# A change to a kernel

A Trainium2 kernel in Tile. Each change is traced through the code before it is run; then its result is given, and at the end why.

## The inputs

From the reference program:

~~~python
D_MODEL = 2048
BATCH = 1
SEQ = 512
DEPTH = 1
DEC_BATCH = 8
DEC_SEQ = 4
PAST_LEN = 4096
PAGE_SIZE = 128
MIX_WIDTH = D_MODEL
ATTN_WIDTH = MIX_WIDTH // 2
POOL_WIDTH = MIX_WIDTH - ATTN_WIDTH
HEAD_DIM = 64
N_HEADS_A = ATTN_WIDTH // HEAD_DIM
DILATED_CONFIGS = ((128, 1), (512, 4), (2048, 16))
MAX_WINDOW = max(w for w, _ in DILATED_CONFIGS)
BLOCK = 128
POOL_WINDOWS = (2, 4, 8, 16)
N_POOL_GROUPS = len(POOL_WINDOWS)
POOL_GROUP_DIM = POOL_WIDTH // N_POOL_GROUPS
POOL_STATE = max(POOL_WINDOWS) - 1
NUM_BUCKETS = 32
MAX_DISTANCE = MAX_WINDOW
D_FF = -(-8 * D_MODEL // (3 * 256)) * 256
IN_COLS = 3 * ATTN_WIDTH + POOL_WIDTH
EPS = 1e-6
kernel_name = "hymba_dilated_pool_decoder_step"
_drawn_inputs = setup_inputs
def setup_inputs(seed: int = 0) -> dict:
    key = jax.random.key(seed)
    ks = jax.random.split(key, 16)
    win_cache = min(MAX_WINDOW, PAST_LEN)
    nrm = jax.random.normal
    f32 = jnp.float32
    return {
        "x_prompt": nrm(ks[0], (BATCH, SEQ, D_MODEL), f32),
        "x_sample": nrm(ks[1], (DEC_BATCH, DEC_SEQ, D_MODEL), f32),
        "cache_k": nrm(ks[2], (DEPTH, DEC_BATCH, win_cache, N_HEADS_A, HEAD_DIM), f32),
        "cache_v": nrm(ks[3], (DEPTH, DEC_BATCH, win_cache, N_HEADS_A, HEAD_DIM), f32),
        "state_pool": nrm(ks[4], (DEPTH, DEC_BATCH, POOL_STATE, POOL_WIDTH), f32),
        "rel_bias": 0.5 * nrm(ks[5], (NUM_BUCKETS, N_HEADS_A), f32),
        "norm_mix": 1.0 + 0.05 * nrm(ks[6], (DEPTH, D_MODEL), f32),
        "w_in": nrm(ks[7], (DEPTH, D_MODEL, IN_COLS), f32) * D_MODEL ** -0.5,
        "w_pool": nrm(ks[8], (DEPTH, N_POOL_GROUPS, POOL_GROUP_DIM, POOL_GROUP_DIM), f32) * POOL_GROUP_DIM ** -0.5,
        "pool_scale": 1.0 + 0.05 * nrm(ks[9], (DEPTH, POOL_WIDTH), f32),
        "w_out": nrm(ks[10], (DEPTH, MIX_WIDTH, D_MODEL), f32) * MIX_WIDTH ** -0.5,
        "norm_ffn": 1.0 + 0.05 * nrm(ks[11], (DEPTH, D_MODEL), f32),
        "w_gate": nrm(ks[12], (DEPTH, D_MODEL, D_FF), f32) * D_MODEL ** -0.5,
        "w_up": nrm(ks[13], (DEPTH, D_MODEL, D_FF), f32) * D_MODEL ** -0.5,
        "w_down": nrm(ks[14], (DEPTH, D_FF, D_MODEL), f32) * D_FF ** -0.5,
        "norm_final": 1.0 + 0.05 * nrm(ks[15], (D_MODEL,), f32),
    }
def setup_inputs(seed=0):
    import zlib
    import numpy as np
    out = dict(_drawn_inputs(seed))
    spreads = {}
    factors = {}
    for name, (base, spread) in spreads.items():
        noise = np.random.default_rng([zlib.crc32(name.encode()), seed]).standard_normal(out[name].shape)
        drawn = base * np.exp(spread * noise) if base else spread * noise
        out[name] = __import__('jax').numpy.asarray(drawn.astype(out[name].dtype))
    for name, factor in factors.items():
        out[name] = (out[name] * factor).astype(out[name].dtype)
    return out
~~~

## The kernel

This version passes the check below. Parts that the changes do not touch are left out, as marked.

~~~python
import math
from collections import deque
from contextlib import ExitStack
import numpy as np
import concourse.bass as bass
import concourse.tile as tile
from concourse import mybir
F32 = mybir.dt.float32
F32R = mybir.dt.float32r
AF = mybir.ActivationFunctionType
ALU = mybir.AluOpType
AX = mybir.AxisListType
PSUM = bass.MemoryType.PSUM
DRAM = bass.MemoryType.DRAM
P = 128
DM = 2048
KT = DM // P
SEQ = 512
DB, DT = 8, 4
NS = DB * DT
TOK = SEQ + NS
HALF = TOK // 2
H, DH = 16, 64
FF = 5632
NFF = FF // P
NB = 32
WC = 2048
EPS = 1e-6
NEG = -1.0e30
CONFIGS = ((128, 1), (512, 4), (2048, 16))
POOL_W = (2, 4, 8, 16)
PST = 15
KEYS = [i for i in range(WC - 512) if i % 16 < DT] + list(range(WC - 512, WC))
NK = len(KEYS)
NJ = NK // P
NL = NK + NS
HL = NL // 2
NK1 = HL - NS
PIECE = 2048
U_ORDER = [6, 7, 4, 5, 2, 3, 0, 1]
CHUNK = 11
def bucket(d):
    if d < NB // 2:
        return max(d, 0)
    v = np.log(np.float32(d) / np.float32(NB // 2)) / np.float32(math.log(WC / (NB // 2))) * np.float32(NB // 2)
    return min(NB // 2 + int(v), NB - 1)
def mult(d):
    return sum(1 for w, s in CONFIGS if 0 <= d <= w and d % s == 0)
def split12(x):
    m, e = np.frexp(np.float64(x))
    hi = np.ldexp(np.round(m * 4096) / 4096, e)
    return np.float32(hi), np.float32(np.float64(x) - hi)
def constants():
    c = {}
# ... lines 55 to 87 left out
    c["sel"] = sel
    c["delta"] = (r[:, None] // NB == np.arange(DT)[None]).astype(np.float32)
    vm = (rb[:, None, None] % 4 == np.arange(4)[None, :, None]) & (rl[:, None, None] == np.arange(P)[None, None] // 64)
    c["vmask"] = vm.astype(np.float32)
    c["sel64"] = ((rh * 32 + rb * 4 + rt)[:, None] == np.arange(64)[None]).astype(np.float32)
    c["rcnt"] = np.ascontiguousarray(np.broadcast_to(1.0 / np.arange(1, 17, dtype=np.float32), (P, 16)))
    c["ident"] = np.eye(P, dtype=np.float32)
    return c
class Stream:
    def __init__(self, nc, pool, units, width, ahead_dma, ahead_prep, held):
        self.nc, self.pool, self.units, self.width = nc, pool, units, width
        self.ahead_dma, self.ahead_prep, self.held = ahead_dma, ahead_prep, held
        self.nd = self.np = self.nu = 0
        self.raw, self.parts = {}, {}
    def load(self, upto):
        while self.nd < min(len(self.units), upto):
            ap = self.units[self.nd]
            t = self.pool.tile([P, self.width, P], F32, tag="raw", name="raw", bufs=self.ahead_dma)
            self.nc.sync.dma_start(t[:, :ap.shape[1]], ap)
            self.raw[self.nd] = (t, ap.shape[1])
            self.nd += 1
    def prep(self, upto):
        nc = self.nc
        bufs = self.ahead_prep + self.held
        while self.np < min(len(self.units), upto):
            self.load(self.np + 1)
            t, n = self.raw.pop(self.np)
            hi = self.pool.tile([P, self.width, P], F32R, tag="whi", name="whi", bufs=bufs)
            lo = self.pool.tile([P, self.width, P], F32R, tag="wlo", name="wlo", bufs=bufs)
            nc.scalar.activation(hi[:, :n], t[:, :n], AF.Copy)
            nc.vector.tensor_sub(lo[:, :n], t[:, :n], hi[:, :n].bitcast(F32))
            self.parts[self.np] = (hi, lo, n)
            self.np += 1
    def next(self):
        self.prep(self.nu + 1 + self.ahead_prep)
        self.load(self.np + self.ahead_dma)
        r = self.parts.pop(self.nu)
        self.nu += 1
        return r
def program(ctx, tc, a):
    nc = tc.nc
    ctx.enter_context(tc.manual_schedule())
    def pool(name, side="left", **k):
        return tc.tile_pool(name=name, bufs=1, side=side, **k)
    cst = ctx.enter_context(pool("cst"))
    dr = ctx.enter_context(tc.tile_pool(name="dr", bufs=1, space=DRAM))
    pacc = ctx.enter_context(tc.tile_pool(name="pacc", bufs=1, space=PSUM))
    dma = nc.sync.dma_start
    gains = cst.tile([P, 3, KT], F32, name="gains")
    nc.scalar.dma_start(gains, a["gains"])
    ones = cst.tile([P, P], F32, name="ones")
    nc.gpsimd.memset(ones, 1.0 / DM)
    fd = dr.tile([H, P, 640], F32, name="fd")
    mixd = [dr.tile([P, TOK], F32, name=f"mixd{i}") for i in range(KT)]
    x1d = [dr.tile([P, TOK], F32, name=f"x1d{i}") for i in range(KT)]
    def two(t):
        return t.rearrange("p (a b) -> p a b", a=2)
    def acc_tile():
        return pacc.tile([P, 2, 512], F32, tag="acc", name="acc", bufs=2)
    def mm3(acc, wh, wl, xh, xl, i, kt, start, stop):
        for h in range(2):
            c = slice(h * HALF, (h + 1) * HALF)
            o = acc[:, h, :HALF]
            nc.tensor.matmul(o, wh[:, i, :], xh[:, kt, c], start=start, stop=False)
            nc.tensor.matmul(o, wh[:, i, :], xl[:, kt, c], start=False, stop=False)
            nc.tensor.matmul(o, wl[:, i, :], xh[:, kt, c], start=False, stop=stop)
    def inv_rms(pool, ssum, banks, out):
        v = pool.tile([P, TOK], F32, name="rv", tag="rv")
        s = pool.tile([P, TOK], F32, name="rs", tag="rs")
        for h in range(2):
            c = slice(h * HALF, (h + 1) * HALF)
            nc.tensor.matmul(banks[h][:, :HALF], ones, ssum[:, c], start=True, stop=True)
            nc.vector.tensor_scalar(v[:, c], banks[h][:, :HALF], EPS, None, op0=ALU.add)
        nc.scalar.activation(s, v, AF.Sqrt)
        nc.vector.reciprocal(out, s)
# ... lines 163 to 166 left out
    UW = 4
    NU = KT // UW
# ... lines 169 to 172 left out
    order += [24 + ft for ft in u_order]
    col = lambda w, nt, u: w[nt][:, UW * u:UW * u + UW, :]
    units = []
    for u in range(NU):
        units += [col(a["w_in"], nt, u) for nt in order[:2]]
    for nt in order[2:]:
        units += [col(a["w_in"], nt, u) for u in range(NU)]
    for i in range(KT // 2):
        for nt in (i, i + KT // 2):
            units += [col(a["w_out"], nt, u) for u in range(NU)]
    chunks = [(c, min(CHUNK, NFF - c)) for c in range(0, NFF, CHUNK)]
    pa = ExitStack()
    wpa = ctx.enter_context(pool("wpa"))
    ws = Stream(nc, wpa, units, UW, 4, 3, 2)
    hp_ = pa.enter_context(pool("hp"))
    hH = hp_.tile([P, KT, TOK], F32R, name="hH")
    hL = hp_.tile([P, KT, TOK], F32R, name="hL")
    rinv = hp_.tile([P, TOK], F32, name="rinv")
    ep = pa.enter_context(pool("ep"))
    psx = ExitStack()
    pS = psx.enter_context(tc.tile_pool(name="pS", bufs=1, space=PSUM))
    accq, acck = acc_tile(), acc_tile()
    with pool("st", side="right") as sp:
        rb33 = sp.tile([NB + 1, H], F32, name="rb33")
        nc.gpsimd.memset(rb33, 1.0)
        nc.scalar.dma_start(rb33[:NB], a["rel_bias"])
        c33 = sp.tile([NB + 1, 640], F32, name="c33")
        nc.scalar.dma_start(c33, a["c33"])
        f_sb = ep.tile([H, 640], F32, name="f_sb", tag="pm")
        fps = pS.tile([P, 2, 512], F32, tag="samp", name="fps")
        for i in range(2):
            nc.tensor.matmul(fps[:H, i, :320], rb33, c33[:, 320 * i:320 * i + 320], start=True, stop=True)
        ssum = sp.tile([P, TOK], F32, name="ssum")
        xts = [None] * KT
        def load_x(lo, hi):
            for kt in range(lo, hi):
                xts[kt] = sp.tile([P, TOK], F32, name="xt", tag="xt", bufs=KT)
                dma(xts[kt], a["xT"][kt])
        def norm_step(kt):
            x = xts[kt]
            gcol = gains[:, 0, kt:kt + 1]
            nc.scalar.activation(hH[:, kt, :], x, AF.Copy, scale=gcol)
            nc.vector.scalar_tensor_tensor(hL[:, kt, :], x, gcol, hH[:, kt, :].bitcast(F32), op0=ALU.mult,
                                           op1=ALU.subtract)
        def square_step(kt):
            if kt == 0:
                nc.scalar.activation(ssum, xts[kt], AF.Square)
            else:
                sq = sp.tile([P, TOK], F32, name="sq", tag="sq", bufs=2)
                nc.scalar.activation(sq, xts[kt], AF.Square)
                nc.vector.tensor_add(ssum, ssum, sq)
        load_x(0, 1)
        ws.load(2)
        load_x(1, 4)
        ws.load(4)
        load_x(4, 8)
        ws.load(5)
        load_x(8, KT)
        nc.vector.tensor_copy(f_sb.rearrange("p (a b) -> p a b", a=2), fps[:H, :, :320])
        norm_step(0)
        ws.prep(2)
        norm_step(1)
        for u in range(NU):
            wq, wk = ws.next(), ws.next()
            for i in range(UW):
                kt = UW * u + i
                if kt + 2 < KT:
                    norm_step(kt + 2)
                square_step(kt)
                for acc, w in ((accq, wq), (acck, wk)):
                    mm3(acc, w[0], w[1], hH, hL, i, kt, kt == 0, kt == KT - 1)
        dma(fd, f_sb[:, None, :].to_broadcast([H, P, 640]))
        inv_rms(sp, ssum, [pS.tile([P, 512], F32, tag=t, name="racc") for t in "ST"], rinv)
    ra = ExitStack()
    at = ra.enter_context(pool("at", side="right"))
    pieces = []
    for g in range(4):
        for kh in range(2):
            for bl in range(4):
                pieces.append((a["ck0"] if kh == 0 else a["ck1"])[g, bl])
        for j in range(NJ):
            pieces.append(a["cv"][g, j])
    NBUF = 3
    loaded = deque()
    state = {"n": 0}
    ident = at.tile([P, P], F32, name="ident")
    rb4 = at.tile([P, H], F32, name="rb4")
    delta = at.tile([P, DT], F32, name="delta")
    bohR = at.tile([P, NL], F32R, name="bohR")
    browR = at.tile([16, NL], F32R, name="browR")
    selR = at.tile([16, P], F32R, name="selR")
    vmask = at.tile([P, 4, P], F32, name="vmask")
    sel64 = at.tile([P, 64], F32, name="sel64")
    btH = at.tile([P, 4, P], F32R, name="btH")
    btL = at.tile([P, 4, P], F32R, name="btL")
    qz = [at.tile([P, 2, 160], F32, name=f"qz{i}") for i in range(4)]
    qd = [at.tile([P, 2, 32], F32, name=f"qd{i}") for i in range(4)]
    kn = [at.tile([P, NS], F32, name=f"kn{i}") for i in range(4)]
    vn = [at.tile([P, P], F32, name=f"vn{i}") for i in range(4)]
    pt7 = at.tile([P, P], F32, name="pt7")
    kvp = [None]
    def load_piece():
        n = state["n"]
        if n < len(pieces):
            src = pieces[n]
            t = kvp[0].tile([P, PIECE], F32, tag="kv", name="kv", bufs=NBUF)
            w = src.shape[1] * src.shape[2]
            v = t[:, :w].rearrange("p (c k) -> p c k", c=src.shape[1])
            dma(v, src)
            loaded.append(v)
            state["n"] = n + 1
    def setup_steps():
        for t in qz + qd + vn + [pt7]:
            nc.gpsimd.memset(t, 0.0)
        with pool("tmp", side="right") as tmp:
# ... lines 288 to 291 left out
            boh = tmp.tile([P, NL], F32, name="boh")
            dma(boh, a["boh"])
            brow = tmp.tile([16, NL], F32, name="brow")
            dma(brow, a["brow"])
            sel = tmp.tile([16, P], F32, name="sel")
# ... lines 297 to 300 left out
            rbH = tmp.tile([P, H], F32R, name="rbH")
            rbL = tmp.tile([P, H], F32R, name="rbL")
            nc.scalar.activation(rbH, rb4, AF.Copy)
            nc.vector.tensor_sub(rbL, rb4, rbH.bitcast(F32))
            nc.scalar.activation(bohR, boh, AF.Copy)
            nc.scalar.activation(browR, brow, AF.Copy)
            nc.scalar.activation(selR, sel, AF.Copy)
            yield
            for src, dst in ((rbH, btH), (rbL, btL)):
                for g in range(4):
                    for hpl in range(2):
                        for hl in range(2):
                            h = 4 * g + 2 * hpl + hl
                            o = dst[:, g, hpl * 64:hpl * 64 + 64].rearrange("p (b l t) -> p b l t", b=DB, l=2)[:, :, hl]
                            nc.vector.tensor_scalar(o, delta[:, None, :].to_broadcast([P, DB, DT]),
                                                    src[:, h:h + 1].bitcast(F32), None, op0=ALU.mult)
                    if g % 2:
                        yield
        kvp[0] = ra.enter_context(pool("kvp", side="right"))
        for _ in range(NBUF):
            load_piece()
        yield
    qT, kT, vT, spl = {}, {}, {}, {}
    def q_out(hp, acc):
        qT[hp] = ep.tile([P, TOK], F32, name="qT", tag="tA")
        nc.vector.scalar_tensor_tensor(two(qT[hp]), acc[:, :, :HALF], DH ** -0.5, two(rinv), op0=ALU.mult, op1=ALU.mult)
    def k_out(hp, acc):
        kT[hp] = ep.tile([P, TOK], F32, name="kT", tag="tB")
        nc.vector.tensor_mul(two(kT[hp]), acc[:, :, :HALF], two(rinv))
        dma(a["k"][hp], kT[hp])
    def v_out(hp, acc):
        vT[hp] = at.tile([P, TOK], F32, name="vT", tag="vT", bufs=2)
        nc.vector.tensor_mul(two(vT[hp]), acc[:, :, :HALF], two(rinv))
        dma(a["v"][hp], vT[hp])
    def spread(hp):
# ... lines 336 to 346 left out
        for n, s in (("q", q), ("k", k)):
            hi = at.tile([P, SEQ], F32R, name=n + "h", tag=n + "h")
            lo = at.tile([P, SEQ], F32R, name=n + "l", tag=n + "l")
# ... lines 350 to 353 left out
    def prompt_steps(hp):
# ... lines 355 to 357 left out
        for s in range(2):
            t = at.tile([P, SEQ], F32, name="th", tag=f"th{s}")
            dma(t, bass.AP(tensor=fd.tensor, offset=fd.offset + (2 * hp + s) * P * 640 + 127, ap=[[639, P], [1, SEQ]]))
            th.append(t)
        pt = pS.tile([P, 4, P], F32, tag="T", name="tps")
        for j in range(4):
            nc.tensor.transpose(pt[:, j], v[:, j * P:(j + 1) * P], ident)
        vtok = at.tile([P, 4, P], F32, name="vtok", tag="vtok")
        nc.vector.tensor_copy(vtok, pt)
        yield
        pt = pS.tile([P, 4, P], F32, tag="T", name="tps")
# ... lines 369 to 371 left out
        ptt = [at.tile([P, 3, SEQ], F32, name="ptt", tag=f"ptt{s}") for s in range(2)]
        probs, sms = {}, {}
        def scores(n):
# ... lines 375 to 378 left out
            ps = pS.tile([P, 512], F32, tag="S", name="S")
# ... lines 380 to 383 left out
            prob = at.tile([P, SEQ], F32, name="prob", tag="prob", bufs=3)
            sm = at.tile([P, 4], F32, name="sm", tag="sm", bufs=4)
# ... lines 386 to 390 left out
        def scaled(n):
            w = (n // 2 + 1) * P
            sm = sms.pop(n)
            nc.vector.reciprocal(sm[:, 3:4], sm[:, 2:3])
            nc.vector.tensor_scalar(probs[n][:, :w], probs[n][:, :w], sm[:, 3:4], None, op0=ALU.mult)
        def turned(n):
            i, s = divmod(n, 2)
            prob = probs.pop(n)
            pt = pS.tile([P, 4, P], F32, tag="T", name="tps")
            for j in range(i + 1):
                nc.tensor.transpose(pt[:, j], prob[:, j * P:(j + 1) * P], ident)
            m = min(i + 1, 3)
            nc.vector.tensor_copy(ptt[s][:, :m, i * P:(i + 1) * P], pt[:, :m])
            if i == 3:
                nc.scalar.activation(ptt[s][:, 1, :P], pt[:, 3], AF.Copy)
# ... lines 406 to 413 left out
        po = pS.tile([P, 512], F32, tag="S", name="O")
# ... lines 415 to 421 left out
        m = at.tile([P, SEQ], F32, name="mp", tag="mp")
# ... lines 423 to 425 left out
    def sample_steps(g):
        ps = pS.tile([P, 2, 512], F32, tag="samp", name="SS")
# ... lines 428 to 447 left out
        sm = at.tile([P, 4], F32, name="sm", tag="sms", bufs=2)
        prob = at.tile([P, NL], F32, name="sprob", tag="sprob")
# ... lines 450 to 457 left out
        ptr = at.tile([P, NJ, P], F32, name="ptr", tag="ptr")
        for half in range(2):
            pt = pS.tile([P, 4, P], F32, tag="T", name="tps")
# ... lines 461 to 472 left out
        pot = pS.tile([P, 2, 512], F32, tag="samp", name="SO")
# ... lines 474 to 487 left out
        vm = at.tile([P, 4, P], F32, name="vm", tag="vm")
# ... lines 489 to 492 left out
        m = at.tile([P, 64], F32, name="ms", tag="ms")
# ... lines 494 to 498 left out
    PAD = 16
    psc = ep.tile([P, 8], F32, name="psc")
    rcnt = ep.tile([P, 16], F32, name="rcnt")
    def u_out(ft, acc):
        g, w = ft // 2, POOL_W[ft // 2]
        st = ep.tile([P, DB, PST], F32, name="st", tag="st")
        dma(st, a["state"][:, ft])
        u = ep.tile([P, PAD + TOK], F32, name="u", tag="tA")
# ... lines 507 to 510 left out
        uc = ep.tile([P, DB, PST + DT], F32, name="uc", tag="uc")
# ... lines 512 to 515 left out
        z = ep.tile([P, TOK], F32, name="z", tag="tB")
        cur, sh, lvl = u, 1, 0
        while sh < w:
            lo = PAD - (w - 2 * sh)
            nxt = ep.tile([P, PAD + SEQ], F32, name="ps", tag=f"ps{lvl % 2}")
# ... lines 521 to 528 left out
        cur, sh, lvl = uc, 1, 0
        while sh < w:
            lo = PST - (w - 2 * sh)
            nxt = ep.tile([P, DB, PST + DT], F32, name="ss", tag=f"ss{lvl % 2}")
            nc.vector.tensor_add(nxt[:, :, lo:], cur[:, :, lo:], cur[:, :, lo - sh:PST + DT - sh])
            cur, sh, lvl = nxt, 2 * sh, lvl + 1
        nc.vector.scalar_tensor_tensor(z[:, SEQ:].rearrange("p (b t) -> p b t", b=DB), cur[:, :, PST:], 1.0 / w,
                                       uc[:, :, PST:], op0=ALU.mult, op1=ALU.subtract)
        yield
        if ft % 2 == 0:
            zH[g] = ep.tile([P, 2, TOK], F32R, name="zH", tag="zH")
            zL[g] = ep.tile([P, 2, TOK], F32R, name="zL", tag="zL")
        nc.scalar.activation(zH[g][:, ft % 2], z, AF.Copy)
        nc.vector.tensor_sub(zL[g][:, ft % 2], z, zH[g][:, ft % 2].bitcast(F32))
    wpp = {}
    def pool_weights(g):
        raw = ep.tile([P, 2, 256], F32, name="wpr", tag="wpr")
        dma(raw, a["w_pool"][:, g])
        wH = ep.tile([P, 2, 256], F32R, name="wpH", tag="wpH")
        wL = ep.tile([P, 2, 256], F32R, name="wpL", tag="wpL")
        nc.scalar.activation(wH, raw, AF.Copy)
        nc.vector.tensor_sub(wL, raw, wH.bitcast(F32))
        wpp[g] = (wH, wL)
    def pool_out(g, psum, done):
        wH, wL = wpp.pop(g)
        for n in range(2):
            m = ep.tile([P, TOK], F32, name="pm", tag="pm")
            for h in range(2):
                o = psum[0].tile([P, 512], F32, tag="T", name="pout", bufs=psum[1])[:, :HALF]
                c = slice(h * HALF, (h + 1) * HALF)
                f = slice(n * P, (n + 1) * P)
                for i in range(2):
                    nc.tensor.matmul(o, wH[:, i, f], zH[g][:, i, c], start=(i == 0), stop=False)
                    nc.tensor.matmul(o, wH[:, i, f], zL[g][:, i, c], start=False, stop=False)
                    nc.tensor.matmul(o, wL[:, i, f], zH[g][:, i, c], start=False, stop=(i == 1))
                nc.vector.tensor_scalar(m[:, c], o, psc[:, 2 * g + n:2 * g + n + 1], None, op0=ALU.mult)
            done(8 + 2 * g + n, m)
            yield
    def project(acc):
        for u in range(NU):
            wh, wl, _ = ws.next()
            for i in range(UW):
                kt = UW * u + i
                mm3(acc, wh, wl, hH, hL, i, kt, kt == 0, kt == KT - 1)
                yield
    def run(gen, n=10 ** 6):
        r = 0
        for _ in range(n):
            r = next(gen, -1)
            if r == -1:
                return -1
        return r or 0
    def finish(queue):
        while queue:
            run(queue.pop())
    SPAN = 3 * KT
    S_FROM, S_TO = 2 * SPAN, 29 * KT
    S_STEPS, P_STEPS = 4 * 16, 16
    clock = {"d": 2 * KT, "s": 0, "p": 0}
    samples = deque()
    prompt = [setup_steps()]
    def tick(lo, hi):
        clock["d"] += 1
        d = clock["d"]
        while prompt and clock["p"] < (d - lo) * P_STEPS / (hi - lo):
            clock["p"] += 1
            if run(prompt[0], 1) < 0:
                prompt.pop()
        while samples and clock["s"] < (d - S_FROM) * S_STEPS / (S_TO - S_FROM):
            r = run(samples[0], 1)
            if r < 0:
                samples.popleft()
            elif r == 0:
                break
            clock["s"] += 1
    for hp in range(8):
        for what, out in enumerate((q_out, k_out, v_out)):
            if hp == 0 and what < 2:
                continue
            acc = acc_tile() if hp else pS.tile([P, 2, 512], F32, tag="samp", name="acc0")
# ... lines 609 to 616 left out
        spread(hp)
        prompt.append(prompt_steps(hp))
        if hp % 2:
            samples.append(sample_steps(hp // 2))
    dma(psc, a["pool_scale"])
    dma(rcnt, a["rcnt"])
    def to_dram(kt, m):
        dma(mixd[kt], m)
    def mix_in(kt, t):
        nc.scalar.activation(mH[:, kt], t, AF.Copy)
        nc.vector.tensor_sub(mL[:, kt], t, mH[:, kt].bitcast(F32))
    staged = deque()
    def mix_load():
        if mixes:
            kt = mixes.popleft()
            t = mp.tile([P, TOK], F32, name="mst", tag="mt", bufs=5)
            dma(t, mixd[kt])
            staged.append((kt, t))
    pb = ExitStack()
    ctx_b = ExitStack()
    mixes = deque()
    pools = deque()
    pp = [pS, 1]
    for n, ft in enumerate(u_order):
        if n == 6:
            finish(prompt)
            while samples:
                run(samples.popleft())
            ra.close()
            psx.close()
            mp = pb.enter_context(pool("mp", side="right"))
            mH = mp.tile([P, KT, TOK], F32R, name="mH")
            mL = mp.tile([P, KT, TOK], F32R, name="mL")
            pp[:] = [pb.enter_context(tc.tile_pool(name="pw", bufs=1, space=PSUM)), 2]
# ... lines 651 to 654 left out
        for i, _ in enumerate(project(acc)):
            tick(8 * SPAN, 8 * SPAN + 3 * KT)
            if pools and run(pools[0], 1) < 0:
                pools.popleft()
            if staged and i % 2 and (n > 6 or i > 5):
                mix_in(*staged.popleft())
                mix_load()
        if n % 2 == 0:
            pool_weights(ft // 2)
        pools.append(u_out(ft, acc))
        run(pools[0], 1)
        if n % 2:
            pools.append(pool_out(ft // 2, pp, to_dram if n < 4 else mix_in))
    m_order = list(range(8)) + [8 + f for f in u_order]
    HK = KT // 2
    T1, T2, T3, T4, B11, B21 = range(6)
    bH = bL = None
    xs = {}
    nts = [nt for i in range(HK) for nt in (i, i + HK)]
    def load_x2(n):
        if n < KT:
            xs[n] = mp.tile([P, TOK], F32, name="xr", tag="mt", bufs=5)
            dma(xs[n], a["xT"][nts[n]])
    load_x2(0)
    for n, nt in enumerate(nts):
        load_x2(n + 1)
        acc = acc_tile()
        for u in range(NU):
            wh, wl, _ = ws.next()
            for i in range(UW):
                j = UW * u + i
                if pools and run(pools[0], 1) < 0:
                    pools.popleft()
                mm3(acc, wh, wl, mH, mL, i, m_order[j], j == 0, j == KT - 1)
        if bH is None:
            assert not pools
            pa.close()
            bp = ctx_b.enter_context(pool("bp"))
            bH = bp.tile([P, 6, HK, HALF], F32R, name="bH")
            bL = bp.tile([P, 6, HK, HALF], F32R, name="bL")
            rinv2 = bp.tile([P, TOK], F32, name="rinv2")
            ssum2 = bp.tile([P, TOK], F32, name="ssum2")
        x1 = mp.tile([P, TOK], F32, name="x1", tag="mt", bufs=5)
        nc.vector.tensor_add(two(x1), acc[:, :, :HALF], two(xs.pop(n)))
        dma(x1d[nt], x1)
        if n % 2 == 0:
            h = mp.tile([P, 2, TOK], F32, name="h", tag="h")
        nc.scalar.activation(h[:, n % 2], x1, AF.Copy, scale=gains[:, 1, nt:nt + 1])
        if n == 0:
            nc.scalar.activation(ssum2, x1, AF.Square)
        else:
            sq = mp.tile([P, TOK], F32, name="sq2", tag="mt", bufs=5)
            nc.scalar.activation(sq, x1, AF.Square)
            nc.vector.tensor_add(ssum2, ssum2, sq)
        if n % 2:
            k = n // 2
            t = mp.tile([P, 4, HALF], F32, name="t", tag="t")
            q = lambda i, j: h[:, i, j * HALF:(j + 1) * HALF]
            nc.vector.tensor_sub(t[:, 0], q(0, 1), q(0, 0))
            nc.vector.tensor_sub(t[:, 1], q(1, 1), t[:, 0])
            nc.vector.tensor_sub(t[:, 2], q(1, 1), q(0, 1))
            nc.vector.tensor_sub(t[:, 3], q(1, 0), t[:, 1])
            nc.scalar.activation(bH[:, 4:, k], h[:, :, :HALF], AF.Copy)
            nc.vector.tensor_sub(bL[:, 4:, k], h[:, :, :HALF], bH[:, 4:, k].bitcast(F32))
            nc.scalar.activation(bH[:, :4, k], t, AF.Copy)
            nc.vector.tensor_sub(bL[:, :4, k], t, bH[:, :4, k].bitcast(F32))
    HF = NFF // 2
    class Winograd:
        P1, P2, P6, P5, P7, P4, P3 = range(7)
        ORDER = (P2, P6, P5, P7, P1, P4, P3)
        def __init__(self, pairs, raw, ops, sums, out):
            self.pairs, self.raw, self.ops, self.sums, self.out = pairs, raw, ops, sums, out
            seq = [(0, self.P1)]
            for i in range(len(pairs)):
                for p in self.ORDER:
                    seq.append((i + 1, p) if p == self.P1 else (i, p))
            self.seq = [x for x in seq if x[0] < len(pairs)]
            self.np, self.nl, self.q, self.s, self.parts, self.bank, self.cp = 0, 0, {}, {}, {}, {}, {}
        def load(self, upto):
            while self.nl < min(upto, len(self.pairs)):
                i = self.nl
                for what in ("a11", "a12", "a21", "a22"):
                    for u in range(2):
                        self.load_unit(i, what, u)
                self.nl += 1
        def load_unit(self, i, what, u):
            if (i, what, u) in self.q:
                return
            pool, tag, bufs = self.raw[what]
            t = pool.tile([P, UW, P], F32, name=what, tag=tag, bufs=bufs)
            w, n0, n1 = self.pairs[i]
            k = (HK if what[2] == "2" else 0) + UW * u
            dma(t, w[n1 if what[1] == "2" else n0][:, k:k + UW, :])
            self.q[i, what, u] = t
        def prep(self, upto):
            while self.np < min(upto, 2 * len(self.seq)):
                (i, p), u = self.seq[self.np // 2], self.np % 2
                r = lambda what: self.q[i, what, u]
                new = lambda tag: self.sums.tile([P, UW, P], F32, name=tag, tag=tag, bufs=2)
                if p == self.P1:
                    x = r("a11")
                elif p == self.P2:
                    x = r("a12")
                elif p == self.P6:
                    s1, x = new("s1"), new("s2")
                    nc.vector.tensor_add(s1, r("a21"), r("a22"))
                    nc.vector.tensor_sub(x, s1, r("a11"))
                    self.s[i, 1, u], self.s[i, 2, u] = s1, x
                elif p == self.P5:
                    x = self.s.pop((i, 1, u))
                elif p == self.P7:
                    x = new("s3")
                    nc.vector.tensor_sub(x, r("a11"), r("a21"))
                    del self.q[i, "a21", u], self.q[i, "a11", u]
                elif p == self.P4:
                    x = self.q.pop((i, "a22", u))
                else:
                    x = new("s3")
                    nc.vector.tensor_sub(x, self.q.pop((i, "a12", u)), self.s.pop((i, 2, u)))
                hi = wpa.tile([P, UW, P], F32R, tag="whi", name="whi", bufs=5)
                lo = wpa.tile([P, UW, P], F32R, tag="wlo", name="wlo", bufs=5)
                nc.scalar.activation(hi, x, AF.Copy)
                nc.vector.tensor_sub(lo, x, hi.bitcast(F32))
                self.parts[self.np] = (hi, lo)
                self.np += 1
        def run(self, between=None):
            for n, (i, p) in enumerate(self.seq):
                if p == self.P1:
                    self.load(i + 2)
                name = {self.P2: "Y", self.P5: "Z", self.P3: "Z"}.get(p, "X")
                start = p in (self.P1, self.P2, self.P5)
                if start:
                    self.bank[i, name] = pC.tile([P, 512], F32, name=name, tag=name, bufs=2 if name == "X" else 1)
                o = self.bank[i, name][:, :HALF]
                bh, bl = self.ops(p)
                for u in range(2):
                    self.prep(2 * n + u + 4)
                    wh, wl = self.parts.pop(2 * n + u)
                    for j in range(UW):
                        k = UW * u + j
                        first, last = start and k == 0, k == HK - 1
                        nc.tensor.matmul(o, wh[:, j], bh[:, k], start=first, stop=False, skip_group_check=True)
                        nc.tensor.matmul(o, wh[:, j], bl[:, k], start=False, stop=False, skip_group_check=True)
                        nc.tensor.matmul(o, wl[:, j], bh[:, k], start=False, stop=last, skip_group_check=True)
                if between:
                    between(n)
                self.out(self, i, p, o)
    fc = ExitStack()
    pC = None
    gd = [dr.tile([P, 2, TOK], F32, name=f"gd{i}") for i in range(HF)]
    pairs = [(a[w], p, p + HF) for p in range(HF) for w in ("w_gate", "w_up")]
    raws = {"a11": (wpa, "raw", 4)}
    ops = {}
    cur = {}
    def ff_out(wn, i, p, o):
        if p == wn.P1:
            cur[i] = fp.tile([P, 2, TOK], F32, name="gu", tag=f"gu{i % 2}")
        r = cur[i]
        c = lambda x, y: r[:, x, y * HALF:(y + 1) * HALF]
        if p in (wn.P1, wn.P6, wn.P7):
            t = fp.tile([P, HALF], F32, name="cp", tag=f"cp{p}")
            nc.scalar.activation(t, o, AF.Copy)
            wn.cp[i, p] = t
        if p == wn.P2:
            nc.vector.tensor_add(c(0, 0), o, wn.cp.pop((i, wn.P1)))
        elif p == wn.P7:
            nc.vector.tensor_add(c(1, 1), wn.bank[i, "Z"][:, :HALF], wn.cp.pop((i, wn.P7)))
        elif p == wn.P4:
            nc.scalar.activation(c(1, 0), o, AF.Copy)
        elif p == wn.P3:
            nc.vector.tensor_add(c(0, 1), o, wn.cp.pop((i, wn.P6)))
            r2 = rinv2[:, None, :].to_broadcast([P, 2, TOK])
            nc.vector.tensor_mul(r, r, r2)
            if i % 2 == 0:
                nc.scalar.activation(r, r, AF.Silu)
            else:
                g = cur.pop(i - 1)
                nc.vector.tensor_mul(g, g, r)
                dma(gd[i // 2], g)
                del cur[i]
    wn = Winograd(pairs, raws, lambda p: ops[p], None, ff_out)
    wn.load_unit(0, "a11", 0)
    wn.load_unit(0, "a11", 1)
    wn.prep(2)
    pb.close()
    fp = fc.enter_context(pool("fp", side="right"))
    pC = fc.enter_context(tc.tile_pool(name="pC", bufs=1, space=PSUM))
    for w in ("a12", "a21", "a22"):
        raws[w] = (fp, w, 4)
    wn.sums = fp
    wn.load(1)
    b22H = fp.tile([P, HK, HALF], F32R, name="b22H")
    b22L = fp.tile([P, HK, HALF], F32R, name="b22L")
    for p, n in ((wn.P1, B11), (wn.P2, B21), (wn.P6, T2), (wn.P5, T1), (wn.P7, T3), (wn.P4, T4)):
        ops[p] = (bH[:, n], bL[:, n])
    ops[wn.P3] = (b22H, b22L)
    b22 = {}
    def between(n):
        if n == 0:
            racc = acc_tile()
            inv_rms(fp, ssum2, (racc[:, 0], racc[:, 1]), rinv2)
        if n < 4:
            for k in (2 * n, 2 * n + 1):
                b22[k] = fp.tile([P, HALF], F32, name="b22", tag="b22", bufs=4)
                dma(b22[k], x1d[HK + k][:, HALF:])
        if 1 <= n < 5:
            for k in (2 * n - 2, 2 * n - 1):
                gcol = gains[:, 1, HK + k:HK + k + 1]
                nc.scalar.activation(b22H[:, k], b22[k], AF.Copy, scale=gcol)
                nc.vector.scalar_tensor_tensor(b22L[:, k], b22[k], gcol, b22H[:, k].bitcast(F32), op0=ALU.mult,
                                               op1=ALU.subtract)
    wn.run(between)
    fc.close()
    ctx_b.close()
    fq = ctx.enter_context(pool("fq"))
    pac2 = ctx.enter_context(tc.tile_pool(name="pac2", bufs=1, space=PSUM))
    ws = Stream(nc, wpa, [a["w_down"][nt][:, k:min(k + UW, c + n), :] for c, n in chunks for nt in range(KT)
                          for k in range(c, c + n, UW)], UW, 4, 3, 2)
    ws.prep(1)
    x2 = fq.tile([P, KT, TOK], F32, name="x2")
    ssum3 = fq.tile([P, TOK], F32, name="ssum3")
    rinv3 = fq.tile([P, TOK], F32, name="rinv3")
    parts = {}
    def load_g(c):
        c0, n = chunks[c]
        gH = fq.tile([P, CHUNK, TOK], F32R, name="gH", tag="gH", bufs=2)
        gL = fq.tile([P, CHUNK, TOK], F32R, name="gL", tag="gL", bufs=2)
        parts[c] = (gH, gL)
        for f in range(n):
            t = fq.tile([P, TOK], F32, name="gst", tag="gst", bufs=3)
            dma(t, gd[(c0 + f) % HF][:, (c0 + f) // HF])
            nc.scalar.activation(gH[:, f], t, AF.Copy)
            nc.vector.tensor_sub(gL[:, f], t, gH[:, f].bitcast(F32))
            yield
    flip = [0]
    def acc4():
        flip[0] ^= 1
        if flip[0]:
            return pac2.tile([P, 2, 512], F32, tag="acc2", name="acc2", bufs=2)
        return acc_tile()
# ... lines 895 to 897 left out
    for ci, (c0, n) in enumerate(chunks):
        gH, gL = parts.pop(ci)
        last = ci == len(chunks) - 1
        ahead = load_g(ci + 1) if not last else None
        for nt in range(KT):
            acc = acc4()
            k = 0
            while k < n:
                wh, wl, m = ws.next()
                for i in range(m):
                    mm3(acc, wh, wl, gH, gL, i, k, k == 0, k == n - 1)
                    k += 1
            if ahead and nt > 1:
                run(ahead, 1)
            nc.vector.tensor_add(two(x2[:, nt]), acc[:, :, :HALF], two(x2[:, nt]))
            if last:
                if nt == 0:
                    nc.scalar.activation(ssum3, x2[:, nt], AF.Square)
                else:
                    sq = fq.tile([P, TOK], F32, name="sq3", tag="sq3", bufs=2)
                    nc.scalar.activation(sq, x2[:, nt], AF.Square)
                    nc.vector.tensor_add(ssum3, ssum3, sq)
    racc = acc4()
    inv_rms(fq, ssum3, (racc[:, 0], racc[:, 1]), rinv3)
    for nt in range(KT):
        nc.vector.scalar_tensor_tensor(x2[:, nt], x2[:, nt], gains[:, 2, nt:nt + 1], rinv3, op0=ALU.mult, op1=ALU.mult)
        dma(a["y"][nt], x2[:, nt])
def kernel(**inputs):
# ... lines 926 to 929 left out
    def tiles(w):
        k, n = w.shape
        return con(w.reshape(k // P, P, n // P, P).transpose(2, 1, 0, 3))
# ... lines 933 to 954 left out
    a = {n: nc.dram_tensor(n, v.shape, mybir.dt.from_np(v.dtype), kind="ExternalInput").ap() for n, v in ins.items()}
    for n, s in outs.items():
        a[n] = nc.dram_tensor(n, s, F32, kind="ExternalOutput").ap()
# ... lines 958 to 964 left out
    sp = res["sp"].reshape(8 * P, DB, PST).transpose(1, 2, 0)
    return (con(y[:SEQ])[None], con(y[SEQ:]).reshape(DB, DT, DM),
            con(k[:SEQ]).reshape(1, 1, SEQ, H, DH), con(v[:SEQ]).reshape(1, 1, SEQ, H, DH), con(pp)[None, None],
            con(k[SEQ:]).reshape(1, DB, DT, H, DH), con(v[SEQ:]).reshape(1, DB, DT, H, DH), con(sp)[None])
~~~

## The check

Each version is built for the chip and then run in the instruction-level simulator with its race detector on. The run must end, and the outputs must be finite and agree with the reference within bounds. A version can fail by a data race, a semaphore race, a deadlock, NaN or inf, wrong values, a read of memory that it has not written, or a refusal by the build. The simulator fills memory that was never written with NaN and refuses most reads of bytes that still belong to an earlier tile. Tile gives a tile its slot at its first write; tiles of one tag take their slots in the order in which the code first writes them, while other ready work may be reordered; a deadlock over slots is found when the kernel is built.

## Change 1, to the kernel above

~~~diff
--- before.py
+++ after.py
@@ -97,7 +97,7 @@
     def __init__(self, nc, pool, units, width, ahead_dma, ahead_prep, held):
         self.nc, self.pool, self.units, self.width = nc, pool, units, width
         self.ahead_dma, self.ahead_prep, self.held = ahead_dma, ahead_prep, held
-        self.nd = self.np = self.nu = 0
+        self.nd = self.nh = self.np = self.nu = 0
         self.raw, self.parts = {}, {}
     def load(self, upto):
         while self.nd < min(len(self.units), upto):
@@ -108,13 +108,18 @@
             self.nd += 1
     def prep(self, upto):
         nc = self.nc
-        bufs = self.ahead_prep + self.held
-        while self.np < min(len(self.units), upto):
-            self.load(self.np + 1)
-            t, n = self.raw.pop(self.np)
-            hi = self.pool.tile([P, self.width, P], F32R, tag="whi", name="whi", bufs=bufs)
-            lo = self.pool.tile([P, self.width, P], F32R, tag="wlo", name="wlo", bufs=bufs)
-            nc.scalar.activation(hi[:, :n], t[:, :n], AF.Copy)
+        bufs = self.ahead_prep + self.held + 1
+        upto = min(len(self.units), upto)
+        while self.np < upto:
+            while self.nh < min(len(self.units), self.np + 2):
+                self.load(self.nh + 1)
+                t, n = self.raw.pop(self.nh)
+                hi = self.pool.tile([P, self.width, P], F32R, tag="whi", name="whi", bufs=bufs)
+                nc.scalar.activation(hi[:, :n], t[:, :n], AF.Copy)
+                self.parts[self.nh] = (t, hi, n)
+                self.nh += 1
+            t, hi, n = self.parts[self.np]
+            lo = self.pool.tile([P, self.width, P], F32R, tag="wlo", name="wlo", bufs=bufs - 1)
             nc.vector.tensor_sub(lo[:, :n], t[:, :n], hi[:, :n].bitcast(F32))
             self.parts[self.np] = (hi, lo, n)
             self.np += 1
@@ -183,7 +188,7 @@
     chunks = [(c, min(CHUNK, NFF - c)) for c in range(0, NFF, CHUNK)]
     pa = ExitStack()
     wpa = ctx.enter_context(pool("wpa"))
-    ws = Stream(nc, wpa, units, UW, 4, 3, 2)
+    ws = Stream(nc, wpa, units, UW, 4, 2, 2)
     hp_ = pa.enter_context(pool("hp"))
     hH = hp_.tile([P, KT, TOK], F32R, name="hH")
     hL = hp_.tile([P, KT, TOK], F32R, name="hL")
@@ -667,7 +672,7 @@
             pools.append(pool_out(ft // 2, pp, to_dram if n < 4 else mix_in))
     m_order = list(range(8)) + [8 + f for f in u_order]
     HK = KT // 2
-    T1, T2, T3, T4, B11, B21 = range(6)
+    B11, B21, T2, T1, T3, T4 = range(6)
     bH = bL = None
     xs = {}
     nts = [nt for i in range(HK) for nt in (i, i + HK)]
@@ -690,8 +695,8 @@
             assert not pools
             pa.close()
             bp = ctx_b.enter_context(pool("bp"))
-            bH = bp.tile([P, 6, HK, HALF], F32R, name="bH")
-            bL = bp.tile([P, 6, HK, HALF], F32R, name="bL")
+            bH = [bp.tile([P, HK, HALF], F32R, name=f"bH{i}") for i in range(6)]
+            bL = [bp.tile([P, HK, HALF], F32R, name=f"bL{i}") for i in range(6)]
             rinv2 = bp.tile([P, TOK], F32, name="rinv2")
             ssum2 = bp.tile([P, TOK], F32, name="ssum2")
         x1 = mp.tile([P, TOK], F32, name="x1", tag="mt", bufs=5)
@@ -714,10 +719,9 @@
             nc.vector.tensor_sub(t[:, 1], q(1, 1), t[:, 0])
             nc.vector.tensor_sub(t[:, 2], q(1, 1), q(0, 1))
             nc.vector.tensor_sub(t[:, 3], q(1, 0), t[:, 1])
-            nc.scalar.activation(bH[:, 4:, k], h[:, :, :HALF], AF.Copy)
-            nc.vector.tensor_sub(bL[:, 4:, k], h[:, :, :HALF], bH[:, 4:, k].bitcast(F32))
-            nc.scalar.activation(bH[:, :4, k], t, AF.Copy)
-            nc.vector.tensor_sub(bL[:, :4, k], t, bH[:, :4, k].bitcast(F32))
+            for n, x in ((B11, q(0, 0)), (B21, q(1, 0)), (T1, t[:, 0]), (T2, t[:, 1]), (T3, t[:, 2]), (T4, t[:, 3])):
+                nc.scalar.activation(bH[n][:, k], x, AF.Copy)
+                nc.vector.tensor_sub(bL[n][:, k], x, bH[n][:, k].bitcast(F32))
     HF = NFF // 2
     class Winograd:
         P1, P2, P6, P5, P7, P4, P3 = range(7)
@@ -729,7 +733,9 @@
                 for p in self.ORDER:
                     seq.append((i + 1, p) if p == self.P1 else (i, p))
             self.seq = [x for x in seq if x[0] < len(pairs)]
-            self.np, self.nl, self.q, self.s, self.parts, self.bank, self.cp = 0, 0, {}, {}, {}, {}, {}
+            self.np = self.nh = self.nl = 0
+            self.q, self.s, self.parts, self.bank, self.cp = {}, {}, {}, {}, {}
+            self.later = deque()
         def load(self, upto):
             while self.nl < min(upto, len(self.pairs)):
                 i = self.nl
@@ -747,8 +753,18 @@
             dma(t, w[n1 if what[1] == "2" else n0][:, k:k + UW, :])
             self.q[i, what, u] = t
         def prep(self, upto):
-            while self.np < min(upto, 2 * len(self.seq)):
-                (i, p), u = self.seq[self.np // 2], self.np % 2
+            upto = min(upto, 2 * len(self.seq))
+            while self.np < upto:
+                while self.nh < min(2 * len(self.seq), self.np + 2):
+                    self.high()
+                x, hi = self.parts[self.np]
+                lo = wpa.tile([P, UW, P], F32R, tag="wlo", name="wlo", bufs=4)
+                nc.vector.tensor_sub(lo, x, hi.bitcast(F32))
+                self.parts[self.np] = (hi, lo)
+                self.np += 1
+        def high(self):
+            if True:
+                (i, p), u = self.seq[self.nh // 2], self.nh % 2
                 r = lambda what: self.q[i, what, u]
                 new = lambda tag: self.sums.tile([P, UW, P], F32, name=tag, tag=tag, bufs=2)
                 if p == self.P1:
@@ -772,11 +788,9 @@
                     x = new("s3")
                     nc.vector.tensor_sub(x, self.q.pop((i, "a12", u)), self.s.pop((i, 2, u)))
                 hi = wpa.tile([P, UW, P], F32R, tag="whi", name="whi", bufs=5)
-                lo = wpa.tile([P, UW, P], F32R, tag="wlo", name="wlo", bufs=5)
                 nc.scalar.activation(hi, x, AF.Copy)
-                nc.vector.tensor_sub(lo, x, hi.bitcast(F32))
-                self.parts[self.np] = (hi, lo)
-                self.np += 1
+                self.parts[self.nh] = (x, hi)
+                self.nh += 1
         def run(self, between=None):
             for n, (i, p) in enumerate(self.seq):
                 if p == self.P1:
@@ -788,7 +802,9 @@
                 o = self.bank[i, name][:, :HALF]
                 bh, bl = self.ops(p)
                 for u in range(2):
-                    self.prep(2 * n + u + 4)
+                    self.prep(2 * n + u + 3)
+                    if self.later:
+                        self.later.popleft()()
                     wh, wl = self.parts.pop(2 * n + u)
                     for j in range(UW):
                         k = UW * u + j
@@ -808,7 +824,7 @@
     cur = {}
     def ff_out(wn, i, p, o):
         if p == wn.P1:
-            cur[i] = fp.tile([P, 2, TOK], F32, name="gu", tag=f"gu{i % 2}")
+            cur[i] = fp.tile([P, 2, TOK], F32, name="gu", tag=f"gu{i % 2}", bufs=2 - i % 2)
         r = cur[i]
         c = lambda x, y: r[:, x, y * HALF:(y + 1) * HALF]
         if p in (wn.P1, wn.P6, wn.P7):
@@ -823,19 +839,20 @@
             nc.scalar.activation(c(1, 0), o, AF.Copy)
         elif p == wn.P3:
             nc.vector.tensor_add(c(0, 1), o, wn.cp.pop((i, wn.P6)))
-            r2 = rinv2[:, None, :].to_broadcast([P, 2, TOK])
-            nc.vector.tensor_mul(r, r, r2)
+            for n in range(2):
+                wn.later.append(lambda n=n: nc.vector.tensor_mul(r[:, n], r[:, n], rinv2))
             if i % 2 == 0:
-                nc.scalar.activation(r, r, AF.Silu)
+                wn.later.append(lambda: nc.scalar.activation(r, r, AF.Silu))
             else:
                 g = cur.pop(i - 1)
-                nc.vector.tensor_mul(g, g, r)
-                dma(gd[i // 2], g)
                 del cur[i]
+                for n in range(2):
+                    wn.later.append(lambda n=n: nc.vector.tensor_mul(g[:, n], g[:, n], r[:, n]))
+                wn.later.append(lambda: dma(gd[i // 2], g))
     wn = Winograd(pairs, raws, lambda p: ops[p], None, ff_out)
     wn.load_unit(0, "a11", 0)
     wn.load_unit(0, "a11", 1)
-    wn.prep(2)
+    wn.prep(1)
     pb.close()
     fp = fc.enter_context(pool("fp", side="right"))
     pC = fc.enter_context(tc.tile_pool(name="pC", bufs=1, space=PSUM))
@@ -846,7 +863,7 @@
     b22H = fp.tile([P, HK, HALF], F32R, name="b22H")
     b22L = fp.tile([P, HK, HALF], F32R, name="b22L")
     for p, n in ((wn.P1, B11), (wn.P2, B21), (wn.P6, T2), (wn.P5, T1), (wn.P7, T3), (wn.P4, T4)):
-        ops[p] = (bH[:, n], bL[:, n])
+        ops[p] = (bH[n], bL[n])
     ops[wn.P3] = (b22H, b22L)
     b22 = {}
     def between(n):
@@ -864,12 +881,14 @@
                 nc.vector.scalar_tensor_tensor(b22L[:, k], b22[k], gcol, b22H[:, k].bitcast(F32), op0=ALU.mult,
                                                op1=ALU.subtract)
     wn.run(between)
+    while wn.later:
+        wn.later.popleft()()
     fc.close()
     ctx_b.close()
     fq = ctx.enter_context(pool("fq"))
     pac2 = ctx.enter_context(tc.tile_pool(name="pac2", bufs=1, space=PSUM))
     ws = Stream(nc, wpa, [a["w_down"][nt][:, k:min(k + UW, c + n), :] for c, n in chunks for nt in range(KT)
-                          for k in range(c, c + n, UW)], UW, 4, 3, 2)
+                          for k in range(c, c + n, UW)], UW, 4, 2, 2)
     ws.prep(1)
     x2 = fq.tile([P, KT, TOK], F32, name="x2")
     ssum3 = fq.tile([P, TOK], F32, name="ssum3")
@@ -881,7 +900,7 @@
         gL = fq.tile([P, CHUNK, TOK], F32R, name="gL", tag="gL", bufs=2)
         parts[c] = (gH, gL)
         for f in range(n):
-            t = fq.tile([P, TOK], F32, name="gst", tag="gst", bufs=3)
+            t = fq.tile([P, TOK], F32, name="gst", tag="gst", bufs=6)
             dma(t, gd[(c0 + f) % HF][:, (c0 + f) // HF])
             nc.scalar.activation(gH[:, f], t, AF.Copy)
             nc.vector.tensor_sub(gL[:, f], t, gH[:, f].bitcast(F32))
~~~

### Trace

1. Hunks, in order.
 - `Stream.__init__`: adds counter `nh`.
 - `Stream.prep`: the `whi` conversion runs one unit ahead of `wlo`. `whi` has `ahead_prep + held + 1` slots, `wlo` one fewer.
 - `ws`: `ahead_prep` goes from 3 to 2.
 - `B11, B21, T2, T1, T3, T4 = range(6)`: renumbered.
 - `bH`, `bL`: lists of six `[P, HK, HALF]` tiles.
 - The four writes into them become twelve, in a loop over `n, x`.
 - `Winograd.__init__`: adds `nh` and the deque `later`.
 - `Winograd.prep` is split into `prep` and `high`. `whi` stays at 5 slots, `wlo` falls to 4.
 - `run`: lookahead 3, and one `later` entry is popped per half step.
 - `gu0` gets 2 slots, `gu1` keeps 1.
 - `ff_out`: scaling, Silu, product and store are deferred.
 - `wn.prep(1)`; `ops` indexes lists; `later` is flushed after `run`; second `Stream` at 2, 2; `gst` gets 6 slots.

2. `Stream` at start. `ws.load(5)` issues raw 4, which needs raw 0's slot before any reader of raw 0 has been emitted. Can that circle? `prep(2)` with np=0 emits hi0, hi1, lo0; with np=1 it emits hi2, lo1. The Sync order is x0, raw0, raw1, x1..x3, raw2, raw3, x4..x7, raw4. Raw 4 waits for hi0 and lo0. Ahead of those stand `f_sb`'s copy and `norm_step(0)`, which need x0, gains, rb33 and c33; the first comes before raw 4 and the others are on the Scalar queue or memset. hi1 and hi2 need raw1 and raw2, also ahead of raw 4. No cycle.

3. `Stream.next` in steady state. `self.prep(self.nu + 1 + self.ahead_prep)` gives np = nu+3 and nh = nu+4. `load(np + 4)` makes nd = nu+7.
 - Live raws are nu+3..nu+6, exactly 4 slots. Raw nu+6 takes the slot of nu+2, whose `tensor_sub` is already emitted.
 - hi nu+3 takes the slot of hi nu-2 (5 slots); lo nu+2 takes that of lo nu-2 (4 slots).
 - Does the q/k phase, which holds two units, break this? Calls nu=0 and nu=1 reach hi 4 and lo 3: exactly 5 and 4 tiles, no reuse. Call nu=2 writes hi5 over hi0 and lo4 over lo0, after the matmuls of units 0 and 1 in the code. Call nu=3 writes hi6 over hi1 and lo5 over lo1, also used.
 - Last trip: `min(len(self.units), self.np + 2)` caps nh at the unit count, and np stops there too. `self.parts[self.np]` exists because nh > np. The popped entry has been overwritten as `(hi, lo, n)` since np > nu.

4. The `bH`/`bL` loop. `for n, x in (...)` rebinds the outer `n` of `for n, nt in enumerate(nts)`. Is the outer value needed afterwards? `k = n // 2` and the test `if n % 2` come before, nothing follows in the body, and `enumerate` supplies the next value. After the loop `n` is not read before being rebound. The mapping: old indices 0..3 held t[0..3] as T1..T4, and 4, 5 held the first halves of h[0], h[1]. Now T1 gets `t[:, 0]`, T2 `t[:, 1]`, T3 `t[:, 2]`, T4 `t[:, 3]`, B11 `q(0, 0)`, B21 `q(1, 0)`. The names, not the numbers, drive `ops[p] = (bH[n], bL[n])`, so each product gets its former operand. All eight k are written: n=1,3,..,15 gives k=0..7. `bh[:, k]` is `[P, 272]` as before.

5. `wn.prep(1)`. np=0 runs `high` for indices 0 and 1, both (0, P1), whose `a11` units were just loaded. Then lo0 is written. Index 2 (P2, `a12`) is not touched, so the missing `raws["a12"]` and `sums=None` are not reached. The old readers of these wpa slots ended with the w_out matmuls.

6. `Winograd.run`, with m = 2n+u. After `prep(m + 3)`, np = m+3 and nh = m+4.
 - hi m+3 replaces hi m-2, lo m+2 replaces lo m-2; matmuls of m-2 are emitted.
 - m=0: indices 2 and 3 need `a12`, supplied by `wn.load(1)`. m=1: index 4 (P6) needs a21, a22, a11: loaded.
 - Middle: (1, P1) is index 10, reached at m=7; pair 1 was loaded at n=0 by `self.load(i + 2)`.
 - End: both counters cap at `2 * len(self.seq)`.

7. Since lo reads `x` later than before, can a sum tile be reused too soon? `high(j)` precedes only `lo(j-1)`. Tag `s3`: P7 at indices 8, 9 and P3 at 14, 15. high(14) needs index 8's tile, whose lo was emitted well before. s1 returns 14 indices later. s2, last read by P3 at 14, 15, is next written at 18, 19. Two slots suffice for each.

8. Raw weights in Winograd. At n=5 `load(3)` issues pair 2; its a12 waits for P3 of pair 0 (high 14 and 15, emitted at m=11 and 12), and a22 for lo 12, 13 (m=10, 11). Does anything before those need a DMA queued behind? Indices below 16 use only pairs 0 and 1, already issued. The b22 loads end at n=3. A `gd` store queued behind is waited for by a later `gu` write and by `load_g`'s reads, both after it in the code. The waits unwind.

9. Deferred work. P3 of pair i is at n=7i+7. For even i the two multiplies pop at 7i+8 and Silu at 7i+9. For odd i: the multiplies at 7i+8, products at 7i+9, store at 7i+10. At most five entries against 14 pops per pair, so the queue empties. Are all quadrants present? P2, P7, P4 and P3 wrote (0,0), (1,1), (1,0), (0,1) before the append. The closures hold `r`, `g` and `i` of their own call, and n is bound by `n=n`.

10. `gu` slots. An even tile i is stored at 7(i+1)+10 = 7i+17, while pair i+2 first writes at 7i+15. One slot would be short there; with `bufs=2 - i % 2` the even tag has two, and the next reuse is at 7i+29. An odd tile is last read at 7i+9 and pair i+2 first writes at 7i+15, so one slot suffices. `rinv2` is written in `between(0)`, long before n=8. The final entries are flushed by `while wn.later` before `fc.close()`, so every gd row is written before `load_g` reads it.

11. Space, per partition. Winograd phase: fp 79296, bp 108800, wpa 26624, cst 704, total 215424 bytes. This is above the 212992 that the Trainium skill's SBUF page gives as approximately usable. The unchanged code already needs mp 89216 + bp 108800 + wpa 28672 + cst 704 = 227392 bytes live together in the w_out loop and builds, so the build's limit lies above that figure; that phase now needs 2048 less. The last phase: fq 156672 + 26624 + 704 = 184000. The split bH sums to the same 52224 bytes. No phase exceeds a level that already builds.

12. Engines and operands. The new Vector multiplies have SBUF operands, all starting at partition 0. No PSUM tag, bank or start flag changes, and the accumulation order in X, Y, Z is the same. The left-out lines 609-616, 651-654 and 895-897 show nothing to test; `next` and `project` keep their interfaces.

13. Weighing: no fault was met. The riskiest new access is the even `gu` tile, still awaiting its product and store when pair i+2 writes; `bufs=2 - i % 2` closes it. Next is the `raw` slot held one step longer, closed by np+4 loads against 4 slots. The forecast is that the version runs to the end with the same values.

Verdict before the run: it passes the check (chance of passing: 92 in 100).

### Result

The version passed the check.

## Why change 1 passed

A near version deadlocked:

~~~text
DeadlockException: Deadlock detected!
Tile wlo_205 (needed by I-206, InstTensorTensor from kernel.py::123) is waiting for a slot of tag 'wlo' (without tag= or offset=, a tile's tag is its name) of pool 'wpa' (bufs=4); all of that tag's slots are held by wlo_181, wlo_185, wlo_191, wlo_195.
Tile raw_207 (needed by I-208, InstDMACopy from kernel.py::106) is waiting for a slot of tag 'raw' (without tag= or offset=, a tile's tag is its name) of pool 'wpa' (bufs=4); all of that tag's slots are held by raw_156, raw_197, raw_199, raw_201.
[cut]
~~~

From that version to this one:

~~~diff
--- before.py
+++ after.py
@@ -109,5 +109,5 @@
     def prep(self, upto):
         nc = self.nc
-        bufs = self.ahead_prep + self.held
+        bufs = self.ahead_prep + self.held + 1
         upto = min(len(self.units), upto)
         while self.np < upto:
@@ -189,5 +189,5 @@
     pa = ExitStack()
     wpa = ctx.enter_context(pool("wpa"))
-    ws = Stream(nc, wpa, units, UW, 4, 3, 2)
+    ws = Stream(nc, wpa, units, UW, 4, 2, 2)
     hp_ = pa.enter_context(pool("hp"))
     hH = hp_.tile([P, KT, TOK], F32R, name="hH")
@@ -889,5 +889,5 @@
     pac2 = ctx.enter_context(tc.tile_pool(name="pac2", bufs=1, space=PSUM))
     ws = Stream(nc, wpa, [a["w_down"][nt][:, k:min(k + UW, c + n), :] for c, n in chunks for nt in range(KT)
-                          for k in range(c, c + n, UW)], UW, 4, 3, 2)
+                          for k in range(c, c + n, UW)], UW, 4, 2, 2)
     ws.prep(1)
     x2 = fq.tile([P, KT, TOK], F32, name="x2")
~~~

The tightest place is the first q/k trip, `wq, wk = ws.next(), ws.next()`: two units are fetched before any matmul of either. With `ws = Stream(nc, wpa, units, UW, 4, 2, 2)` the second call ends at `np` 4 and `nh` 5. It has made lo 0 to 3 and hi 0 to 4, exactly the 4 `wlo` and 5 `whi` slots of `bufs = self.ahead_prep + self.held + 1`. No `wlo` or `whi` slot is reused before unit 0's matmuls are emitted.

The near version had 3, 2 and no `+ 1`: still 5 and 4 slots, but the second call reached `np` 5. The fifth lo needed lo 0's slot. By the code `nh` reached 6 as well, so the sixth hi needed hi 0's slot on the Scalar queue; the printed part of the message does not list it. Unit 0's matmuls for kt 2 and 3 need `hL` from `norm_step(2)` and `norm_step(3)`, whose Vector instructions are queued behind that subtract. The message fits: `wlo_205` waits while four `wlo` tiles hold all slots. `raw_207` waits with `raw_156` among the holders, likely the fifth unit's raw, which the stuck subtract must read.

The kernel before the change had 5 `wlo` slots for the same five lo tiles. The deciding rule, from the message and the code: where `tc.manual_schedule()` fixes an engine's order, a slot wait must not stand ahead, on that engine's queue, of work that the last readers of all the holders need.

On a chip. No chip run of this version is shown, and a pass in the simulator leaves that open.

The trace in hindsight. The forecast was right. Step 3 decided it: "exactly 5 and 4 tiles, no reuse" recounts, as do the byte sums of step 11. Step 9 is false in "P3 of pair i is at n=7i+7" for the last pair: no next P1 follows, so pair 43's P3 is at n = 307, which is 7·43+6. The flush after `run` covers its entries. Step 12 leaves the omitted lines untested. The pass settles the space doubt of step 11 for the build and the deferred `gu` order of steps 9 and 10 in the simulator.

To carry over. When a weight stream's look-ahead or slot counts change, count the tiles made by the last of several `next()` calls that come before the first matmul, for each tag. If one exceeds the slots, check whether the waiting instruction stands ahead, on its queue, of work those matmuls need.
